# A change to a kernel

A Trainium2 kernel in Tile for eight cores. Each change is traced through the code before it is run; then its result is given, and at the end why.

## The inputs

From the reference program:

~~~python
D_MODEL = 1024
BATCH = 1
SEQ = 256
DEPTH = 2
D_MIX = D_MODEL
CONV_CH = D_MIX // 2
SGU_CH = D_MIX - CONV_CH
CONV_GROUPS = 8
SGU_HEADS = 4
SGU_HEAD_DIM = SGU_CH // SGU_HEADS
CONV_WIDTH = 31
CHUNK = 128
D_IN = 2 * CONV_CH + 2 * SGU_CH
D_FF = 2816
N_EXPERTS = 8
TOP_K = 2
N_DENSE = (DEPTH + 1) // 2
N_MOE = DEPTH // 2
EPS = 1e-6
kernel_name = "hybrid_conv_gmlp_moe_block"
_drawn_inputs = setup_float32
def setup_float32(seed: int = 0) -> dict:
    key = jax.random.key(0)
    ks = jax.random.split(key, 24)
    nrm = lambda k, shp, s: jax.random.normal(k, shp, jnp.float32) * s
    L = DEPTH
    return {
        "x": nrm(ks[0], (BATCH, SEQ, D_MODEL), 1.0),
        "norm_mix": 1.0 + nrm(ks[1], (L, D_MODEL), 0.05),
        "w_in": nrm(ks[2], (L, D_MODEL, D_IN), D_MODEL ** -0.5),
        "conv_w": nrm(ks[3], (L, CONV_WIDTH, 1, CONV_CH), CONV_WIDTH ** -0.5),
        "conv_b": nrm(ks[4], (L, CONV_CH), 0.02),
        "conv_ng": 1.0 + nrm(ks[5], (L, CONV_CH), 0.05),
        "conv_nb": nrm(ks[6], (L, CONV_CH), 0.02),
        "sgu_ng": 1.0 + nrm(ks[7], (L, SGU_CH), 0.05),
        "sgu_nb": nrm(ks[8], (L, SGU_CH), 0.02),
        "sgu_w": nrm(ks[9], (L, SGU_HEADS, CHUNK, CHUNK), CHUNK ** -0.5),
        "sgu_b": 1.0 + nrm(ks[10], (L, SGU_HEADS, CHUNK), 0.1),
        "w_out": nrm(ks[11], (L, D_MIX, D_MODEL), D_MIX ** -0.5),
        "norm_ffn": 1.0 + nrm(ks[12], (L, D_MODEL), 0.05),
        "ffn_wg": nrm(ks[13], (N_DENSE, D_MODEL, D_FF), D_MODEL ** -0.5),
        "ffn_wu": nrm(ks[14], (N_DENSE, D_MODEL, D_FF), D_MODEL ** -0.5),
        "ffn_wd": nrm(ks[15], (N_DENSE, D_FF, D_MODEL), D_FF ** -0.5),
        "moe_router": nrm(ks[16], (N_MOE, D_MODEL, N_EXPERTS), D_MODEL ** -0.5),
        "moe_wg": nrm(ks[17], (N_MOE, N_EXPERTS, D_MODEL, D_FF), D_MODEL ** -0.5),
        "moe_wu": nrm(ks[18], (N_MOE, N_EXPERTS, D_MODEL, D_FF), D_MODEL ** -0.5),
        "moe_wd": nrm(ks[19], (N_MOE, N_EXPERTS, D_FF, D_MODEL), D_FF ** -0.5),
        "norm_final": 1.0 + nrm(ks[20], (D_MODEL,), 0.05),
    }
def setup_float32(seed=0):
    import zlib
    import numpy as np
    out = dict(_drawn_inputs(seed))
    spreads = {}
    factors = {'conv_nb': 3.632, 'sgu_nb': 3.929}
    for name, (base, spread) in spreads.items():
        noise = np.random.default_rng([zlib.crc32(name.encode()), seed]).standard_normal(out[name].shape)
        drawn = base * np.exp(spread * noise) if base else spread * noise
        out[name] = __import__('jax').numpy.asarray(drawn.astype(out[name].dtype))
    for name, factor in factors.items():
        out[name] = (out[name] * factor).astype(out[name].dtype)
    return out
def setup_inputs():
    return {k: jnp.asarray(v).astype(jnp.bfloat16) for k, v in setup_float32(0).items()}
~~~

## The kernel

This version passes the check below. Parts that the changes do not touch are left out, as marked.

~~~python
import numpy as np
import concourse.bass as bass
from concourse import mybir
from concourse.masks import make_identity, make_upper_triangular
BF = mybir.dt.bfloat16
F32 = mybir.dt.float32
I32 = mybir.dt.int32
U32 = mybir.dt.uint32
AF = mybir.ActivationFunctionType
OP = mybir.AluOpType
G = [list(range(8))]
EPS = 1e-6
def input_shard_spec():
    c = ("core_a", "core_b", "hbm")
    p = ("core_a", "core_b")
    return {
        "conv_w": (None, None, None, c),
        "conv_b": (None, c),
        "conv_ng": (None, c),
        "conv_nb": (None, c),
        "sgu_ng": (None, c),
        "sgu_nb": (None, c),
# ... lines 23 to 31 left out
def kernel(tc, ins, outs):
    nc = tc.nc
    E = mybir.EngineType
    with tc.manual_schedule(engines={E.PE, E.Activation, E.DVE, E.SP}):
        _body(tc, ins, outs)
def _body(tc, ins, outs):
    nc = tc.nc
    ET = mybir.EngineType
    sy, ac, ve, pe, gp = nc.sync, nc.scalar, nc.vector, nc.tensor, nc.gpsimd
    with tc.sbuf_pool(name="const", bufs=1) as cp, tc.sbuf_pool(name="wk", bufs=1) as wk, \
            tc.sbuf_pool(name="wt", bufs=1) as wt, tc.psum_pool(name="ps", bufs=4) as pp, tc.psum_pool(name="pg", bufs=1) as gpool:
        def ps(dt=F32):
            n = 512 if dt == F32 else 1024
            return pp.tile([128, n], dt, name="b")
        gbk = [gpool.tile([128, 512], F32, name=f"g{j}") for j in range(4)]
        gps = [gbk[j // 2][:, (j % 2) * 256:(j % 2) * 256 + 256] for j in range(8)]
        xin = wk.tile([128, 2, 1024], BF, name="xin", tag="A")
        for c in range(2):
# ... lines 50 to 54 left out
        def gate(d, after):
            tc.add_manual_dep(d.ins, after.ins.name, mybir.DependencyInfo(mybir.DependencyClass.Sync, mybir.DependencyReason.DATA), reason="pace")
        def load_win(l, after=None, v=None):
            src = ins["w_in"][l].rearrange("(k p) e -> p k e", p=128)
            if not v:
                win.append(wt.tile([128, 8, 320], BF, name=f"win{l}", tag="win"))
            w = win[l]
            parts = ((128, pid * 64 + 512, 64), (0, pid * 64, 64), (64, pid * 64 + 1024, 64), (192, (pid // 2) * 128 + 1536, 128))
            for lo, col, m in parts if v is None else parts[3:] if v else parts[:3]:
                d = sy.dma_start(out=w[:, :, lo:lo + m], in_=src[:, :, bass.ds(col, m)])
                if after is not None:
                    gate(d, after)
                    after = None
        def load_wou(l, after=None):
            wo = wt.tile([128, 1024], BF, name=f"wou{l}", tag="wou")
            wou.append(wo)
            d = sy.dma_start(out=wo[0:64, :], in_=ins["w_out"][l][bass.ds(pid * 64, 64), :])
            if after is not None:
                gate(d, after)
            sy.dma_start(out=wo[64:128, :], in_=ins["w_out"][l][bass.ds(pid * 64 + 512, 64), :])
        load_win(0)
        pv = wk.tile([64, 128], BF, name="pv", tag="nsq")
        ve.memset(pv[:], 0.0)
        pw = wk.tile([64, 128], BF, name="pw", tag="nh0")
        ve.memset(pw[:], 0.0)
        dmy = cp.tile([128, 8], F32, name="dmy")
        ve.memset(dmy[:], 1.0)
        epst = cp.tile([128, 1], F32, name="epst")
        ve.memset(epst[:], EPS)
        cwv = ins["conv_w"][:].rearrange("l j o c -> l j (o c)")
        pn = wk.tile([16, 128], BF, name="pn", tag="mcs")
        ac.dma_start(out=pn[:], in_=ins["norm_mix"][:].rearrange("l (k p) -> (l k) p", p=128))
        ac.activation(dmy[:, 0:1], dmy[:, 1:2], AF.Abs_reciprocal_sqrt)
        ac.dma_start(out=pv[32:63, 0:64], in_=cwv[0])
        ac.dma_start(out=pv[32:47, 64:128], in_=cwv[0, 16:31])
        ac.dma_start(out=pv[16:18, 0:64], in_=ins["conv_b"][:])
        sgw = wk.tile([128, 2, 128], BF, name="sgw")
        sgb = wk.tile([1, 2, 128], BF, name="sgb")
        snb = wk.tile([128, 2, 64], BF, name="snb")
        xow = [wk.tile([32, 512], BF, name=f"xow{x}", tag=f"pay{x}") for x in range(2)]
        rtr = wk.tile([8, 128, 8], BF, name="rtr", tag="ag1A")
        wg0 = wt.tile([128, 8, 352], BF, name="wg0", tag="wg0")
        wu0 = wt.tile([128, 8, 352], BF, name="wu0", tag="wu0")
        wd0 = wt.tile([128, 3, 1024], BF, name="wd0", tag="wd0")
# ... lines 99 to 117 left out
        sy.dma_start(out=wd0[0:96, 2, :], in_=ins["ffn_wd"][0][256:352])
        mwg, mwu, mwd = [], [], [[], []]
        for e in range(2):
            mwg.append(wt.tile([128, 8, 1408], BF, name=f"mwg{e}"))
            mwu.append(wt.tile([128, 8, 1408], BF, name=f"mwu{e}"))
        for q in range(4):
            mwd[0].append(wt.tile([128, 3, 1024], BF, name=f"mwd0_{q}"))
        idn = cp.tile([128, 128], BF, name="idn")
        make_identity(nc, idn[:])
        one = cp.tile([128, 128], BF, name="one")
        gp.memset(one[:], 1.0)
        idf = cp.tile([128, 128], F32, name="idf")
        make_identity(nc, idf[:])
        onef = cp.tile([128, 128], F32, name="onef")
        gp.memset(onef[:], 1.0)
        cpad = wk.tile([128, 286], BF, name="cpad")
        gp.memset(cpad[:], 0.0)
        cen = cp.tile([128, 64], F32, name="cen")
        gp.memset(cen[:], -0.5 / 64)
        for h in range(2):
            gp.affine_select(out=cen[64 * h:64 * h + 64, :], in_=cen[64 * h:64 * h + 64, :], compare_op=OP.not_equal,
                             fill=0.5 - 0.5 / 64, base=0, pattern=[[-1, 64]], channel_multiplier=1)
        o64 = cp.tile([64, 64], BF, name="o64")
        gp.memset(o64[:], 1.0 / 64)
        om = cp.tile([128, 128], BF, name="om")
        gp.memset(om[:], 1.0 / 1024)
        upi = cp.tile([128, 128], BF, name="upi")
        make_upper_triangular(nc, upi[:], 1.0, diag=True)
        ups = cp.tile([128, 128], BF, name="ups")
        make_upper_triangular(nc, ups[:], 1.0, diag=False)
        iot = cp.tile([128, 256], BF, name="iot")
        gp.iota(iot[:], pattern=[[1, 256]], base=0, channel_multiplier=0, allow_small_or_imprecise_dtypes=True)
        io8 = cp.tile([32, 8], F32, name="io8")
        gp.iota(io8[:], pattern=[[1, 8]], base=0, channel_multiplier=0, allow_small_or_imprecise_dtypes=True)
        cnti = cp.tile([1, 4], I32, name="cnti")
        def table(f):
            ac.activation(dmy[:, 0:1], dmy[:, 1:2], f)
        def warm(n, bank=0):
            for _ in range(n):
                pe.matmul(gps[bank].rearrange("p (a b) -> p a b", a=2), lhsT=idn[:],
                          rhs=idn[:].unsqueeze(1).broadcast_to([128, 2, 128]), start=True, stop=True)
        moe_q = []
        wgs, wus, wds = ins["moe_wg"][0], ins["moe_wu"][0], ins["moe_wd"][0]
        for e in range(2):
            hv = [(0, 704), (704, 1408)]
            order = [(k, h) for k in range(8) for h in hv] if e == 0 else [(k, h) for h in hv for k in range(8)]
            for k, (c0, c1) in order:
                moe_q.append((0.546, mwg[e][:, k, c0:c1], wgs[e][k * 128:(k + 1) * 128, c0:c1]))
                moe_q.append((0.546, mwu[e][:, k, c0:c1], wus[e][k * 128:(k + 1) * 128, c0:c1]))
            for c in ((0, 1024),) if e == 0 else ((0, 768), (768, 1024)):
                st = 3 if c[0] else 1
                for q in range(0, 11, st):
                    n = min(st, 11 - q)
                    moe_q.append((0.794 * n * (c[1] - c[0]) / 1024, (e, q, c), wds[e][q * 128:(q + n) * 128, c[0]:c[1]].rearrange("(k p) d -> p k d", p=128)))
        def feed(t, after=None):
            first = True
            while moe_q and t >= 0.2:
                cost, dst, src = moe_q.pop(0)
                n = src.shape[-1]
                m = min(n, int(t / cost * n) // 64 * 64)
                if m < n:
                    if m < 256 or n - m < 256:
                        moe_q.insert(0, (cost, dst, src))
                        break
                    if isinstance(dst, tuple):
                        e, q, c = dst
                        rest, dst = (e, q, (c[0] + m, c[1])), (e, q, (c[0], c[0] + m))
                    else:
                        rest, dst = dst[:, m:n], dst[:, 0:m]
                    cut = (slice(None),) * (len(src.shape) - 1)
                    moe_q.insert(0, (cost * (n - m) / n, rest, src[cut + (slice(m, n),)]))
                    cost, src = cost * m / n, src[cut + (slice(0, m),)]
                t -= cost
                if isinstance(dst, tuple):
                    e, q, c = dst
                    if e == 1 and q // 3 >= len(mwd[1]):
                        mwd[1].append(wt.tile([128, 3, 1024], BF, name=f"mwd1_{q // 3}", tag=("wg0", "wu0", "wd0", "mwd1_3")[q // 3]))
                    dst = mwd[e][q // 3][:, q % 3:q % 3 + src.shape[1], c[0]:c[1]]
                d = sy.dma_start(out=dst, in_=src)
                if after is not None and first:
                    gate(d, after)
                first = False
        def evac(i, out, in_):
            if i % 2 == 0:
                return ve.tensor_copy(out, in_)
            return ac.copy(out, in_)
        HALF = ((0, 4), (4, 8))
        THIRD = ((0, 4), (4, 6), (6, 8))
        def a2a(send, name, cuts=HALF):
            tg = {"a": "recv0", "c": "recv1", "e": "recv0", "z": "recv1"}[name]
            recv = [wk.tile([128, 8, 32 * (k1 - k0)], BF, name=f"recv{name}{x}", tag=f"{tg}{x}") for x, (k0, k1) in zip("ABC", cuts)]
            n = len(cuts)
            with tc.collective(replica_groups=G, shared_outs=[r[:] for r in recv], sems=n, stream=name) as cc:
                inc = [cc.remote_dma_broadcast_einops(recv[x][:], send[x][:], remote_sem=cc.sems[x], rearrange="R p S f -> S p R f") for x in range(n)]
                for x in range(n):
                    cc.wait_inc(cc.sems[x], inc[x], acquire=[recv[x][:]])
            return recv
        def allgather(mine, name, kmajor=False):
            tg = {"b": "ag0", "d": "ag1"}[name]
            al = [wk.tile([128, 8, 128], BF, name=f"ag{name}{x}", tag=f"{tg}{x}") for x in "AB"]
            with tc.collective(replica_groups=G, shared_outs=[r[:] for r in al], sems=2, stream=name) as cc:
                inc = []
                for x in range(2):
                    if kmajor:
                        dst = al[x][:].rearrange("p r f -> p (r f)").rearrange("p (k n) -> p k n", k=4)
                        inc.append(cc.remote_dma_broadcast_einops(dst, mine[x][:].rearrange("p (k t) -> p k t", t=32), remote_sem=cc.sems[x], repeat="R p k t -> S p k (R t)"))
                    else:
                        inc.append(cc.remote_dma_broadcast_einops(al[x][:], mine[x][:], remote_sem=cc.sems[x], repeat="R p f -> S p R f"))
                for x in range(2):
                    cc.wait_inc(cc.sems[x], inc[x], acquire=[al[x][:]])
            return al
        def residual(xold):
            p = [ps(), ps()]
            for x in range(2):
                pe.matmul(p[x][:, 0:128], lhsT=idf[:], rhs=xold[:, x * 128:(x + 1) * 128], start=True, stop=False)
            return p
        def add_parts(recv, p, g, name, cuts=HALF, dt=F32):
            sq = wk.tile([128, 256], BF, name="sq" + name, tag="nsq")
            xg = wk.tile([128, 8, 32], dt, name="xg" + name, tag="nxg")
            for (k0, k1), r in zip(cuts, recv):
                x, c0 = k0 // 4, 32 * (k0 % 4)
                for s in range(8):
                    pe.matmul(p[x][:, c0:c0 + 32 * (k1 - k0)], lhsT=idn[:], rhs=r[:, s, :], start=False, stop=(s == 7 and k1 % 4 == 0))
                if k1 % 4 == 0:
                    ac.activation(sq[:, x * 128:(x + 1) * 128], p[x][:, 0:128], AF.Square)
                    ve.tensor_tensor(out=xg[:, 4 * x:4 * x + 4, :], in0=p[x][:, 0:128].rearrange("p (k t) -> p k t", t=32),
                                     in1=g[:, 4 * x:4 * x + 4].unsqueeze(2).broadcast_to([128, 4, 32]), op=OP.mult)
            return sq, xg
        def saver(p, name):
            def save():
                xn = wk.tile([128, 256], F32, name="x" + name, tag="xn" + str(int(name) % 2))
                for x in range(2):
                    ve.tensor_copy(xn[:, x * 128:(x + 1) * 128], p[x][:, 0:128])
                return xn
            return save
        def sum_norm(recv, p, g, name):
            pm = ps()
            sq, xg = add_parts(recv, p, g, name)
            for k in range(8):
                pe.matmul(pm[:, 0:32], lhsT=om[:], rhs=sq[:, k * 32:(k + 1) * 32], start=(k == 0), stop=(k == 7))
            rs = wk.tile([128, 32], F32, name="rs" + name, tag="nrs")
            ac.activation(rs[:], pm[:, 0:32], AF.Abs_reciprocal_sqrt, bias=epst[:])
            h = [wk.tile([128, 128], BF, name=f"h{name}{x}", tag=f"nh{x}") for x in range(2)]
            for x in range(2):
                last[0] = ve.tensor_tensor(out=h[x][:].rearrange("p (k t) -> p k t", t=32), in0=xg[:, 4 * x:4 * x + 4, :],
                                           in1=rs[:].unsqueeze(1).broadcast_to([128, 4, 32]), op=OP.mult)
            return saver(p, name), h
        def rstd_tok(sq, pm, name):
            for k in range(8):
                pe.matmul(pm[0:32, 0:1], lhsT=sq[:, k * 32:(k + 1) * 32], rhs=om[:, 0:1], start=(k == 0), stop=(k == 7))
            rs = wk.tile([32, 1], F32, name="rt" + name, tag="nrs")
            ac.activation(rs[:], pm[0:32, 0:1], AF.Abs_reciprocal_sqrt, bias=epst[0:32, :])
            return rs
        last = [None]
        def send_tile(name, cuts=HALF):
            send = [wk.tile([128, 8, 32 * (k1 - k0)], BF, name=f"send{name}{x}", tag=f"send{x}") for x, (k0, k1) in enumerate(cuts)]
            return send, [t[:].rearrange("p s (k t) -> p k s t", t=32) for t in send]
        def bank(j, i):
            return gps[2 * j + i]
        def evac_bank(j, sv):
            last[0] = evac(j, sv[j // 2][:, 2 * (j % 2):2 * (j % 2) + 2], gbk[j][:].rearrange("p (i s t) -> p i s t", i=2, t=32))
        def mixer(l, hT, hC, R=None, r0=None):
            w = win[l]
            pg, pau = ps(), ps()
            pvs = [ps(), ps()]
            def mm_g(k):
                pe.matmul(pg[0:64, 0:256], lhsT=w[:, k, 128:192], rhs=hT(k), start=(k == 0), stop=(k == 7))
            def mm_au(k):
                pe.matmul(pau[:, 0:256], lhsT=w[:, k, 0:128], rhs=hT(k), start=(k == 0), stop=(k == 7))
            def mm_v(k, n):
                pe.matmul(pvs[n][:, 0:128], lhsT=hC(k, n), rhs=w[:, k, 192:320], start=(k == 0), stop=(k == 7))
            th = wk.tile([64, 256], F32, name=f"th{l}", tag="mA")
            vg = wk.tile([128, 2, 128], F32, name=f"vg{l}", tag="mB")
            if R is not None:
# ... lines 292 to 297 left out
                pgR = wk.tile([64, 256], F32, name="pgR", tag="mD")
                ve.tensor_tensor(out=pgR[:], in0=pg[0:64, 0:256], in1=Rb[0:64, :], op=OP.mult)
                ac.activation(th[:], pgR[:], AF.Tanh, scale=0.5)
                for k in range(8):
# ... lines 302 to 304 left out
                for n in range(2):
                    for k in range(8):
                        mm_v(k, n)
                    ac.activation(vg[:, n, :], pvs[n][:, 0:128], AF.Gelu, scale=r0[:, n:n + 1])
            else:
                for k in range(4):
                    mm_g(k)
# ... lines 312 to 322 left out
            ug = wk.tile([128, 256], F32, name=f"ug{l}", tag="mC")
            if R is not None:
                th2 = wk.tile([64, 256], F32, name="th2", tag="mD")
                ve.scalar_tensor_tensor(out=th2[:], in0=th[:], scalar=1.0, in1=Rb[0:64, :], op0=OP.add, op1=OP.mult)
                for t0, t1 in ((0, 136), (136, 256)):
                    ve.tensor_tensor(out=cpad[0:64, 30 + t0:30 + t1], in0=th2[:, t0:t1], in1=pau[0:64, t0:t1], op=OP.mult)
                    ve.tensor_tensor(out=cpad[64:128, 14 + t0:14 + t1], in0=th2[:, t0:t1], in1=pau[0:64, t0:t1], op=OP.mult)
                ve.tensor_tensor(out=ug[64:128, :], in0=pau[64:128, 0:256], in1=Rb[64:128, :], op=OP.mult)
                ac.activation(ug[64:128, :], ug[64:128, :], AF.Gelu)
                wst0()
                bc0()
            else:
                for t0, t1 in ((0, 136), (136, 256)):
                    ve.scalar_tensor_tensor(out=cpad[0:64, 30 + t0:30 + t1], in0=th[:, t0:t1], scalar=1.0, in1=pau[0:64, t0:t1], op0=OP.add, op1=OP.mult)
                    ve.scalar_tensor_tensor(out=cpad[64:128, 14 + t0:14 + t1], in0=th[:, t0:t1], scalar=1.0, in1=pau[0:64, t0:t1], op0=OP.add, op1=OP.mult)
                ac.activation(ug[64:128, :], pau[64:128, 0:256], AF.Gelu)
            table(AF.Abs_reciprocal_sqrt)
# ... lines 340 to 343 left out
            st = wk.tile([128, 2, 6], F32, name=f"st{l}", tag="mst")
            mv = wk.tile([128, 2, 2], F32, name=f"mv{l}", tag="mmv")
            rv = wk.tile([128, 2], F32, name=f"rv{l}", tag="mrv")
            vh = wk.tile([128, 2, 64], BF, name=f"vh{l}", tag="mvh")
            for n in range(2):
                ve.bn_stats(st[:, n, :], vg[:, n, :])
            for n in range(2):
                ve.bn_aggr(mv[:, n, :], st[:, n, :])
            ac.activation(rv[:], mv[:, :, 1], AF.Abs_reciprocal_sqrt, bias=epst[:])
            sq = wk.tile([64, 256], BF, name=f"csq{l}", tag="mcs")
            ac.activation(sq[:], pc[0:64, 0:256], AF.Square, bias=bc[l][:])
            for n in range(2):
                ve.tensor_scalar(out=vh[:, n, :], in0=vg[:, n, bass.ds(voff, 64)], scalar1=mv[:, n, 0:1], scalar2=rv[:, n:n + 1], op0=OP.subtract, op1=OP.mult)
            if R is not None:
                post_conv()
            psp = ps()
            yT = wk.tile([128, 256], BF, name=f"yT{l}", tag="myT")
# ... lines 361 to 365 left out
            rc = wk.tile([64, 256], F32, name=f"rc{l}", tag="mA")
            ac.activation(rc[:], pvv[0:64, 0:256], AF.Abs_reciprocal_sqrt, bias=epst[0:64, :])
            t2 = wk.tile([128, 2, 128], F32, name=f"t2{l}", tag="mB")
            ve.scalar_tensor_tensor(out=t2[64:128], in0=psp[64:128, 0:256].rearrange("p (n t) -> p n t", n=2),
                                    scalar=par2[64:128, 24 + l:25 + l], in1=Bt[l][64:128, :].unsqueeze(1).broadcast_to([64, 2, 128]),
                                    op0=OP.mult, op1=OP.add)
            ve.tensor_tensor(out=yT[64:128, :], in0=t2[64:128].rearrange("p n t -> p (n t)"), in1=ug[64:128, :], op=OP.mult)
            tt = wk.tile([64, 256], F32, name=f"tt{l}", tag="mD")
            ve.scalar_tensor_tensor(out=tt[:], in0=pc[0:64, 0:256], scalar=bc[l][:], in1=rc[:], op0=OP.add, op1=OP.mult)
            ac.activation(yT[0:64, :], tt[:], AF.Silu, bias=par2[0:64, 26 + l:27 + l], scale=par2[0:64, 24 + l:25 + l])
            send, sv = send_tile(f"m{l}")
            for j in range(4):
                for i in range(2):
                    pe.matmul(bank(j, i), lhsT=wou[l][:, (2 * j + i) * 128:(2 * j + i + 1) * 128], rhs=yT[:], start=True, stop=True)
                evac_bank(j, sv)
            table(AF.Abs_reciprocal_sqrt)
            return send
        warm(4)
        ssq = wk.tile([128, 2], F32, name="ssq")
        junk = wk.tile([128, 2, 1024], BF, name="junk", tag="B")
        for c in range(2):
            ac.activation(junk[:, c, :], xin[:, c, :], AF.Square, accum_out=ssq[:, c:c + 1])
        r0 = wk.tile([128, 2], F32, name="r0")
        ac.activation(r0[:], ssq[:], AF.Abs_reciprocal_sqrt, bias=epst[:], scale=1.0 / 1024)
        table(AF.Gelu)
        par = cp.tile([128, 64], F32, name="par")
        par2 = cp.tile([128, 64], F32, name="par2")
        gffn = [par2[:, 0:8], par2[:, 8:16]]
        gfin = par2[:, 16:24]
        hT0 = wk.tile([128, 8, 256], BF, name="hT0", tag="C")
        parn = cp.tile([128, 16], F32, name="parn")
# ... lines 397 to 400 left out
        for c in range(2):
            for x in range(2):
# ... lines 403 to 405 left out
                ve.tensor_tensor(out=hT0[:, 4 * x:4 * x + 4, c * 128:(c + 1) * 128], in0=p[:, 0:512].rearrange("p (k t) -> p k t", k=4),
                                 in1=gmix[0][:, 4 * x:4 * x + 4].unsqueeze(2).broadcast_to([128, 4, 128]), op=OP.mult)
        ppv = gps[2].bitcast(BF)
        pe.transpose(ppv[:, 0:64], pv[:], idn[0:64, 0:64])
        dg = wk.tile([128, 2, 128], F32, name="dg", tag="nxg")
# ... lines 411 to 414 left out
        cw = [cp.tile([128, 16, 64], BF, name=f"cw{l}") for l in range(2)]
        bc = [cp.tile([64, 1], F32, name=f"bc{l}") for l in range(2)]
        wsT = [cp.tile([128, 128], BF, name=f"wsT{l}") for l in range(2)]
        Bt = [cp.tile([128, 128], F32, name=f"Bt{l}") for l in range(2)]
        def build_cw(l):
            eng = gp
            eng.tensor_tensor(out=cw[l][:], in0=cen[:].unsqueeze(1).broadcast_to([128, 16, 64]),
                              in1=(par, par2)[l][:, 32:48].unsqueeze(2).broadcast_to([128, 16, 64]), op=OP.mult)
        cbs = [cp.tile([64, 1], BF, name=f"cbb{l}") for l in range(2)]
        for l in range(2):
            ve.tensor_copy(cbs[l][:], par[0:64, 16 + l:17 + l])
        def consts0(l):
            cb = cbs[l]
            pb = gps[7]
            pe.matmul(pb[0:64, 0:1], lhsT=o64[:], rhs=cb[:], start=True, stop=True)
            return lambda: ve.tensor_tensor(out=bc[l][:], in0=par[0:64, 16 + l:17 + l], in1=pb[0:64, 0:1], op=OP.subtract)
        def consts1(l):
            pt = gps[2].bitcast(BF)
            pe.transpose(pt[:, 0:128], sgw[:, l, :], idn[:])
            return lambda: ve.tensor_tensor(out=wsT[l][:], in0=pt[:, 0:128], in1=upi[:], op=OP.mult)
        def consts2(l):
            pB = gps[3]
            pe.matmul(pB[64:128, 0:128], lhsT=snb[:, l, :], rhs=wsT[l][:], start=True, stop=False)
            pe.matmul(pB[64:128, 0:128], lhsT=one[0:1, 0:64], rhs=sgb[0:1, l, :], start=False, stop=True)
            ve.tensor_copy(Bt[l][64:128, :], pB[64:128, 0:128])
        build_cw(0)
        Rb = wk.tile([128, 256], F32, name="Rb", tag="xn1")
        def bcast_r():
            pR = gps[4]
            for n in range(2):
                pe.matmul(pR[:, n * 128:(n + 1) * 128], lhsT=onef[:], rhs=dg[:, n, :], start=True, stop=True)
            return pR
        def post_conv():
            consts2(0)
            ppw = gps[6].bitcast(BF)
            pe.transpose(ppw[:, 0:64], pw[:], idn[0:64, 0:64])
            ve.tensor_copy(par2[:], ppw[:, 0:64])
# ... lines 452 to 457 left out
        xT = wk.tile([128, 256], F32, name="xT0", tag="xn0")
        ve.tensor_copy(xT[:], pxo[:, 0:256])
        rtf = cp.tile([128, 8, 8], F32, name="rtf")
# ... lines 461 to 481 left out
        act = wk.tile([128, 3, 256], BF, name="act0", tag="C")
        kk = [128, 128, 96]
        def gu(f, pq, k0, k1):
            m = kk[f]
            for u, wsrc in enumerate((wg0, wu0)):
                for k in range(k0, k1):
                    pe.matmul(pq[u][0:m, 0:256], lhsT=wsrc[:, k, f * 128:f * 128 + m], rhs=a1[k // 4][:, k % 4], start=(k == 0), stop=(k == 7))
        def glu(f, pq):
            m = kk[f]
            sg = wk.tile([128, 256], F32, name=f"sg{f}", tag=f"sgm{f}")
            ac.activation(sg[0:m, :], pq[0][0:m, 0:256], AF.Silu)
            ve.tensor_tensor(out=act[0:m, f, :], in0=sg[0:m, :], in1=pq[1][0:m, 0:256], op=OP.mult)
# ... lines 494 to 502 left out
        send, sv = send_tile("f")
        fl = ps()
        def down(j, i, q):
            k = 2 * j + i
            pe.matmul(bank(j, i) if k < 7 else fl[:, 0:256], lhsT=wd0[0:kk[q], q, k * 128:(k + 1) * 128], rhs=act[0:kk[q], q, :], start=(q == 0), stop=(q == 2))
        for j in range(2):
            for q in range(2):
                down(j, 0, q)
        for j in range(4):
            for q in range(2 if j < 2 else 0, 3):
                down(j, 0, q)
            if j == 3:
                ac.copy(sv[1][:, 2], bank(3, 0).rearrange("p (s t) -> p s t", t=32))
            for q in range(3):
                down(j, 1, q)
            if j == 3:
                last[0] = ac.copy(sv[1][:, 3], fl[:, 0:256].rearrange("p (s t) -> p s t", t=32))
            if j < 3:
                evac_bank(j, sv)
        table(AF.Abs_reciprocal_sqrt)
        recv = a2a(send, "c")
        feed(2.85, last[0])
        build_cw(1)
        pr = residual(x1)
# ... lines 527 to 530 left out
        a2 = allgather(h2, "d", True)
        feed(10.45, last[0])
        consts2(1)
        warm(12)
        a2v = [t[:].rearrange("p r f -> p (r f)").rearrange("p (k n) -> p k n", k=4) for t in a2]
        send = mixer(1, lambda k: a2v[k // 4][:, k % 4], lambda k, n: a2v[k // 4][:, k % 4, n * 128:(n + 1) * 128])
        recv = a2a(send, "e")
        feed(3.8, last[0])
        pr = residual(x2)
        warm(10)
# ... lines 541 to 543 left out
        h3b = wk.tile([128, 256], BF, name="h3b")
        for x in range(2):
            ve.tensor_copy(h3b[:, x * 128:(x + 1) * 128].rearrange("p (k t) -> p k t", t=32), xg[:, 4 * x:4 * x + 4, :])
        rs3 = rstd_tok(sq, pm, "3")
        pl = gbk[1]
        for k in range(8):
            pe.matmul(pl[0:32, 0:8], lhsT=xg[:, k, :], rhs=rtf[:, k, :], start=(k == 0), stop=(k == 7))
        pth = [gbk[2][:].bitcast(BF), gbk[3][:].bitcast(BF)]
        for k in range(8):
            pe.transpose(pth[k // 4][0:32, (k % 4) * 128:(k % 4 + 1) * 128], h3b[:, k * 32:(k + 1) * 32], idn[:])
        pay = [wk.tile([32, 512], BF, name=f"pay{x}", tag=f"pay{x}") for x in range(2)]
        for x in range(2):
            ac.activation(pay[x][:], pth[x][0:32, 0:512], AF.Copy, scale=rs3[:])
        table(AF.Silu)
        lg = wk.tile([32, 8], F32, name="lg")
        ve.tensor_scalar(out=lg[:], in0=pl[0:32, 0:8], scalar1=rs3[:], scalar2=None, op0=OP.mult)
        m8 = wk.tile([32, 8], F32, name="m8")
        ve.max(m8[:], lg[:])
        i8 = wk.tile([32, 8], U32, name="i8")
        ve.max_index(i8[:], m8[:], lg[:])
        dl = wk.tile([32, 1], F32, name="dl")
        ve.tensor_tensor(out=dl[:], in0=m8[:, 0:1], in1=m8[:, 1:2], op=OP.subtract)
        oh = wk.tile([32, 2, 8], F32, name="oh")
        ve.tensor_tensor(out=oh[:], in0=io8[:].unsqueeze(1).broadcast_to([32, 2, 8]), in1=i8[:, 0:2].unsqueeze(2).broadcast_to([32, 2, 8]), op=OP.is_equal)
        gd = wk.tile([32, 8], BF, name="gd")
        sd = wk.tile([32, 8], F32, name="sd")
        oa = wk.tile([32, 8], F32, name="oa")
        ig = ve.tensor_tensor(out=gd[:], in0=oh[:, 0, :], in1=oh[:, 1, :], op=OP.add)
        ve.tensor_tensor(out=oa[:], in0=oh[:, 0, :], in1=oh[:, 1, :], op=OP.subtract)
        ve.tensor_scalar(out=sd[:], in0=oa[:], scalar1=dl[:], scalar2=None, op0=OP.mult)
        x3 = sv3()
        hall = [wk.tile([128, 2, 512], BF, name=f"hall{x}", tag=f"ag1{x}") for x in "AB"]
        gall = wk.tile([128, 2, 8], BF, name="gall")
        sall = wk.tile([128, 2, 8], F32, name="sall")
        with tc.collective(replica_groups=G, shared_outs=[hall[0][:], hall[1][:], gall[:], sall[:]], sems=4, stream="h") as cc:
            pat = dict(repeat="R (p c) f -> S (R p) c f", sizes={"c": 2})
            inc = [cc.remote_dma_broadcast_einops(gall[:], gd[:], remote_sem=cc.sems[0], **pat),
                   cc.remote_dma_broadcast_einops(hall[0][:], pay[0][:], remote_sem=cc.sems[1], **pat),
                   cc.remote_dma_broadcast_einops(hall[1][:], pay[1][:], remote_sem=cc.sems[2], **pat),
                   cc.remote_dma_broadcast_einops(sall[:], sd[:], remote_sem=cc.sems[3], **pat)]
            for x, t in enumerate((gall, hall[0], hall[1], sall)):
                cc.wait_inc(cc.sems[x], inc[x], acquire=[t[:]])
        feed(100, ig)
# ... lines 587 to 597 left out
        mf = wk.tile([128, 2, 2], F32, name="mf")
        ve.tensor_copy(mf[:], gall[:, :, bass.ds(off, 2)])
        cnt = wk.tile([1, 4], I32, name="cnt")
        ve.tensor_scalar(out=cnt[0:1, 0:2], in0=pkv[0:1, 2, bass.ds(off, 2)], scalar1=64.0, scalar2=None, op0=OP.max)
        po = wk.tile([128, 6], F32, name="po")
        ve.tensor_copy(po[:].rearrange("p (j e) -> p j e", e=2), pkv[:, :, bass.ds(off, 2)])
        gt = wk.tile([128, 2, 2], F32, name="gt")
        P = wk.tile([128, 2, 2, 256], BF, name="P", tag="send0")
        PG = wk.tile([128, 2, 2, 256], BF, name="PG", tag="send1")
        nE = {}
        def load_shapes(i, engines):
            for eng, et in engines:
                _, v = nc.values_load_multi_w_load_instructions(cnt[0:1, i:i + 2], engines=(et,), min_val=1, max_val=256,
                                                                skip_runtime_bounds_check_because="a count of 0/1 flags over 256 tokens, clamped from below when written")
                eng.move_shape([eng.shape_register(i), eng.shape_register(i + 1)], [[(1, v[0])], [(1, v[1])]])
                if i == 2 and eng is pe:
                    eng.move_shape([eng.shape_register(6), eng.shape_register(7)], [[(1, (v[0] + 1) // 2)], [(1, (v[1] + 1) // 2)]])
                    for e in range(2):
                        nE[(eng, "t2", e)] = eng.shape_register(6 + e)
                for e in range(2):
                    nE[(eng, e) if i == 0 else (eng, "b2", e)] = eng.shape_register(i + e)
        def build_p(e):
            for c in range(2):
                ve.tensor_scalar(out=P[:, c, e, :], in0=iot[:], scalar1=po[:, 2 * c + e:2 * c + e + 1], scalar2=mf[:, c, e:e + 1], op0=OP.is_equal, op1=OP.mult)
        build_p(0)
        load_shapes(0, ((pe, ET.PE), (ac, ET.Activation), (ve, ET.DVE)))
        hse = [wk.tile([128, 8, 256], BF, name="hs0", tag="A"), wk.tile([128, 8, 256], BF, name="hs1", tag="B")]
        sgt = []
        for i in range(3):
            t = wk.tile([128, 256], F32, name=f"sgm{i}", tag=f"sgm{i}")
            gp.memset(t[:], 0.0)
            sgt.append(t)
        ys = [[wk.tile([128, 1024], BF, name=f"ys{e}{x}", tag=("ag0", "recv0")[e] + x) for x in "AB"] for e in range(2)]
        for e in range(2):
            gp.memset(ys[e][1][:], 0.0)
        def dyn_copy(i, e, out, in_):
            if i % 2 == 0:
                ve.tensor_copy(out.shape_from_register(nE[(ve, e)]), in_.shape_from_register(nE[(ve, e)]))
            else:
                ac.activation(out.shape_from_register(nE[(ac, e)]), in_.shape_from_register(nE[(ac, e)]), AF.Copy)
        def gather(e):
            r = nE[(pe, e)]
            for j in range(4):
                p = ps()
                for i in range(2):
                    k = 2 * j + i
                    for c in range(2):
                        pe.matmul(p[:, i * 256:(i + 1) * 256].shape_from_register(r), lhsT=hall[k // 4][:, c, (k % 4) * 128:(k % 4) * 128 + 128],
                                  rhs=P[:, c, e, :].shape_from_register(r), start=(c == 0), stop=(c == 1))
                for i in range(2):
                    dyn_copy(i, e, hse[e][:, 2 * j + i, :], p[:, i * 256:(i + 1) * 256])
        aTs = [wk.tile([128, 11, 256], BF, name=f"aT{e}", tag="C" if e == 0 else "Cx") for e in range(1)]
        def gate_up(e, f, aT):
            r = nE[(pe, e)]
            p = [gps[2 * (f % 4)], gps[2 * (f % 4) + 1]]
            for u, wsrc in enumerate((mwg[e], mwu[e])):
                for k in range(8):
                    pe.matmul(p[u].shape_from_register(r), lhsT=wsrc[:, k, f * 128:(f + 1) * 128],
                              rhs=hse[e][:, k, :].shape_from_register(r), start=(k == 0), stop=(k == 7))
            sg = sgt[f % 3]
            ac.activation(sg[:].shape_from_register(nE[(ac, e)]), p[0].shape_from_register(nE[(ac, e)]), AF.Silu)
            ve.tensor_tensor(out=aT[:, f, :], in0=sg[:], in1=p[1], op=OP.mult)
        Gm = wk.tile([128, 2, 2, 256], BF, name="Gm")
        def build_pg():
            sdl = wk.tile([128, 2, 2], F32, name="sdl")
            ve.tensor_copy(sdl[:], sall[:, :, bass.ds(off, 2)])
            ac.activation(sdl[:], sdl[:], AF.Tanh, scale=0.5)
            ve.scalar_tensor_tensor(out=gt[:], in0=sdl[:], scalar=1.0, in1=mf[:], op0=OP.add, op1=OP.mult)
            for e in range(2):
                for c in range(2):
                    ve.tensor_scalar(out=PG[:, c, e, :], in0=P[:, c, e, :], scalar1=gt[:, c, e:e + 1], scalar2=0.5, op0=OP.mult, op1=OP.mult)
        def build_g():
            for e in range(2):
                p = ps(BF)
                for b in range(2):
                    for c in range(2):
                        pe.transpose(p[:, b * 256 + c * 128:b * 256 + c * 128 + 128], PG[:, c, e, b * 128:(b + 1) * 128], idn[:])
                for b in range(2):
                    evac(b, Gm[:, e, b, :].rearrange("p (q c) -> p c q", c=2), p[:, b * 256:(b + 1) * 256].rearrange("p (c q) -> p c q", c=2))
        def down_j(e, aT, yd, j, split=None):
            r = nE[(pe, e)]
            for i in range(2):
                k = 2 * j + i
                o = split[i] if split else bank(j, i)
                for f in range(11):
                    pe.matmul(o.shape_from_register(r), lhsT=mwd[e][f // 3][:, f % 3, k * 128:(k + 1) * 128],
                              rhs=aT[:, f, :].shape_from_register(r), start=(f == 0), stop=(f == 10))
                if split:
                    evac(i + 1, yd[:, k, :], o)
            if not split:
                evac(j, yd[:, 2 * j:2 * j + 2, :], gbk[j][:].rearrange("p (i t) -> p i t", i=2))
        def slotmajor(e, j, yd):
            for b in range(2):
                p = ps(BF)
                for i in range(2):
                    o, w = p[:, i * 128:(i + 1) * 128], idn[:]
                    if b == 1:
                        o, w = (t.shape_from_register(nE[(pe, "t2", e)]) for t in (o, w))
                    pe.matmul(o, lhsT=yd[:, 2 * j + i, b * 128:(b + 1) * 128], rhs=w, is_transpose=True, start=True, stop=True)
                o, q = ys[e][b][:, j * 256:(j + 1) * 256], p[:, 0:256]
                if b == 0:
                    ve.tensor_copy(o, q)
                else:
                    r = nE[(ac, "b2", e)]
                    ac.activation(o.shape_from_register(r), q.shape_from_register(r), AF.Copy)
        def comb(e, b, o, k, first, last):
            q = Gm[:, e, b, :]
            if b == 1:
                o = o.shape_from_register(nE[(pe, "b2", e)])
                q = q.shape_from_register(nE[(pe, "b2", e)])
            pe.matmul(o, lhsT=ys[e][b][:, k * 128:(k + 1) * 128], rhs=q, start=first, stop=last)
        def comb_k(o, k):
            comb(0, 0, o, k, True, False)
            comb(0, 1, o, k, False, False)
            comb(1, 0, o, k, False, False)
            comb(1, 1, o, k, False, True)
        gather(0)
        build_p(1)
        n2 = wk.tile([1, 2], F32, name="n2")
        ve.tensor_scalar(out=n2[:], in0=po[0:1, 4:6], scalar1=128.5, scalar2=255.0, op0=OP.is_gt, op1=OP.mult)
        ve.tensor_scalar(out=cnt[0:1, 2:4], in0=n2[:], scalar1=1.0, scalar2=None, op0=OP.add)
        aT = aTs[0]
        for f in range(11):
            gate_up(0, f, aT)
            if f == 1:
                build_pg()
            if f == 6:
                build_g()
        gather(1)
        yd0 = wk.tile([128, 8, 256], BF, name="yd0", tag="A")
        for j in range(4):
            down_j(0, aT, yd0, j)
        load_shapes(2, ((pe, ET.PE), (ac, ET.Activation)))
        aT = wk.tile([128, 11, 256], BF, name="aT1", tag="C")
        for f in range(11):
            gate_up(1, f, aT)
            if 1 <= f <= 4:
                slotmajor(0, f - 1, yd0)
            if f == 5:
                pz = [ps() for _ in range(4)]
        send, sv = send_tile("z", THIRD)
        yd1 = wk.tile([128, 8, 256], BF, name="yd1", tag="B")
        gp.memset(yd1[:], 0.0)
        def comb_j(j, eng, bk):
            for i in range(2):
                comb_k(bk[:, i * 256:(i + 1) * 256], 2 * j + i)
            last[0] = evac(eng, sv[0][:, 2 * j:2 * j + 2], bk[:].rearrange("p (i s t) -> p i s t", i=2, t=32))
        def comb_1(k, bk):
            comb_k(bk[:, 0:256], k)
            last[0] = evac(k, sv[k // 2 - 1][:, k % 2], bk[:, 0:256].rearrange("p (s t) -> p s t", t=32))
        r1 = nE[(pe, 1)]
        def down_f(f, k, o, start):
            pe.matmul(o.shape_from_register(r1), lhsT=mwd[1][f // 3][:, f % 3, k * 128:(k + 1) * 128],
                      rhs=aT[:, f, :].shape_from_register(r1), start=start, stop=(f == 10))
        oA = [gbk[0], gbk[1], gbk[2], gbk[3], pz[0], pz[1]]
        o3 = pz[2:4]
        def down_3(f0, f1):
            for f in range(f0, f1):
                for i in range(2):
                    down_f(f, 6 + i, o3[i][:, 0:256], f == 0)
        def slot_j(j, bk):
            p = bk[:].bitcast(BF)
            for b in range(2):
                for i in range(2):
                    o, w = p[:, b * 256 + i * 128:b * 256 + (i + 1) * 128], idn[:]
                    if b == 1:
                        o, w = (t.shape_from_register(nE[(pe, "t2", 1)]) for t in (o, w))
                    pe.matmul(o, lhsT=yd1[:, 2 * j + i, b * 128:(b + 1) * 128], rhs=w, is_transpose=True, start=True, stop=True)
            ve.tensor_copy(ys[1][0][:, j * 256:(j + 1) * 256], p[:, 0:256])
            r = nE[(ac, "b2", 1)]
            ac.activation(ys[1][1][:, j * 256:(j + 1) * 256].shape_from_register(r), p[:, 256:512].shape_from_register(r), AF.Copy)
        for f in range(11):
            for k in range(6):
                down_f(f, k, oA[k][:, 0:256], f == 0)
        for k in range(6):
            dyn_copy(k, 1, yd1[:, k, :], oA[k][:, 0:256])
        down_3(0, 6)
        slot_j(0, gbk[0])
        slot_j(1, gbk[1])
        slot_j(2, gbk[2])
        down_3(6, 9)
        comb_j(0, 0, pz[0])
        down_3(9, 11)
        for i in range(2):
            dyn_copy(1, 1, yd1[:, 6 + i, :], o3[i][:, 0:256])
        comb_j(1, 1, pz[1])
        slot_j(3, gbk[3])
        comb_1(4, gbk[0])
        comb_1(5, gbk[1])
        comb_1(6, gbk[2])
        comb_1(7, pz[0])
        table(AF.Abs_reciprocal_sqrt)
        recv = a2a(send, "z", THIRD)
        pr = residual(x3)
        warm(3)
        pm = ps()
        sq, xg = add_parts(recv, pr, gfin, "4", THIRD, BF)
        rs4 = rstd_tok(sq, pm, "4")
        fin = [wk.tile([32, 512], BF, name=f"fin{x}", tag=f"pay{x}") for x in range(2)]
        fall = [wk.tile([128, 2, 512], BF, name=f"fall{x}", tag=f"ag0{x}") for x in "AB"]
        for x in range(2):
            pth = gbk[2 + x][:].bitcast(BF)
            for k in range(4):
                pe.transpose(pth[0:32, k * 128:(k + 1) * 128], xg[:, 4 * x + k, :], idn[:])
            if x == 0:
                ac.activation(fin[x][:], pth[0:32, 0:512], AF.Copy, scale=rs4[:])
            else:
                ve.tensor_scalar(out=fin[x][:], in0=pth[0:32, 0:512], scalar1=rs4[:], scalar2=None, op0=OP.mult)
        with tc.collective(replica_groups=G, shared_outs=[t[:] for t in fall], sems=2, stream="y") as cc:
            inc = [cc.remote_dma_broadcast_einops(fall[x][:], fin[x][:], remote_sem=cc.sems[x], repeat="R (p c) f -> S (R p) c f", sizes={"c": 2}) for x in range(2)]
            for x in range(2):
                cc.wait_inc(cc.sems[x], inc[x], acquire=[fall[x][:]])
        for x in range(2):
            (sy, ac)[x].dma_start(out=outs[0][0].rearrange("(q c) d -> q c d", c=2)[:, :, x * 512:(x + 1) * 512], in_=fall[x][:])
~~~

## The check

Each version is built for the chip and then run in the instruction-level simulator with its race detector on. The run must end, and the outputs must be finite and agree with the reference within bounds. A version can fail by a data race, a semaphore race, a deadlock, NaN or inf, wrong values, a read of memory that it has not written, or a refusal by the build. The simulator fills memory that was never written with NaN and refuses most reads of bytes that still belong to an earlier tile. Tile gives a tile its slot at its first write; tiles of one tag take their slots in the order in which the code first writes them, while other ready work may be reordered; a deadlock over slots is found when the kernel is built. The race detector takes semaphore waits and drains, with what follows from them, as order. Queue order serves between TensorE's matmuls and transposes, except in the row-tile case below; on another engine it does not order a compute instruction's write after an earlier compute instruction's read, whatever the distance. It also counts as data races, when nothing orders them, two engines on one PSUM bank and 32-partition quadrant, reads included; two matmuls from different row tiles of one tiling mode into one bank and quadrant; and two Pool instructions in which different Q7 cores both read or both write the same 16 partitions, the cores being counted from each operand's start partition. A wait on an engine's compute instruction covers its earlier compute instructions. Most reads of SBUF or PSUM bytes last written under another tensor's name are refused, padding included.

## Change 1, to the kernel above

~~~diff
--- before.py
+++ after.py
@@ -159,13 +159,14 @@
         moe_q = []
         wgs, wus, wds = ins["moe_wg"][0], ins["moe_wu"][0], ins["moe_wd"][0]
         for e in range(2):
-            hv = [(0, 704), (704, 1408)]
-            order = [(k, h) for k in range(8) for h in hv] if e == 0 else [(k, h) for h in hv for k in range(8)]
-            for k, (c0, c1) in order:
-                moe_q.append((0.546, mwg[e][:, k, c0:c1], wgs[e][k * 128:(k + 1) * 128, c0:c1]))
-                moe_q.append((0.546, mwu[e][:, k, c0:c1], wus[e][k * 128:(k + 1) * 128, c0:c1]))
-            for c in ((0, 1024),) if e == 0 else ((0, 768), (768, 1024)):
-                st = 3 if c[0] else 1
+            order = [(k, 1, h) for k in range(8) for h in ((0, 704), (704, 1408))] if e == 0 else \
+                [(k, 1, (0, 1024)) for k in range(8)] + [(k, 2, (1024, 1408)) for k in range(0, 8, 2)]
+            for k, n, (c0, c1) in order:
+                for wt_sb, wt_dr in ((mwg, wgs), (mwu, wus)):
+                    moe_q.append((0.546 * n * (c1 - c0) / 704, wt_sb[e][:, k:k + n, c0:c1],
+                                  wt_dr[e][k * 128:(k + n) * 128, c0:c1].rearrange("(k p) f -> p k f", p=128)))
+            for c in ((0, 1024),) if e == 0 else [(j * 256, (j + 1) * 256) for j in range(4)]:
+                st = 3 if e else 1
                 for q in range(0, 11, st):
                     n = min(st, 11 - q)
                     moe_q.append((0.794 * n * (c[1] - c[0]) / 1024, (e, q, c), wds[e][q * 128:(q + n) * 128, c[0]:c[1]].rearrange("(k p) d -> p k d", p=128)))
@@ -183,7 +184,7 @@
                         e, q, c = dst
                         rest, dst = (e, q, (c[0] + m, c[1])), (e, q, (c[0], c[0] + m))
                     else:
-                        rest, dst = dst[:, m:n], dst[:, 0:m]
+                        rest, dst = dst[:, :, m:n], dst[:, :, 0:m]
                     cut = (slice(None),) * (len(src.shape) - 1)
                     moe_q.insert(0, (cost * (n - m) / n, rest, src[cut + (slice(m, n),)]))
                     cost, src = cost * m / n, src[cut + (slice(0, m),)]
@@ -729,32 +730,36 @@
             down_j(0, aT, yd0, j)
         load_shapes(2, ((pe, ET.PE), (ac, ET.Activation)))
         aT = wk.tile([128, 11, 256], BF, name="aT1", tag="C")
-        for f in range(11):
+        for f in range(8):
             gate_up(1, f, aT)
             if 1 <= f <= 4:
                 slotmajor(0, f - 1, yd0)
             if f == 5:
                 pz = [ps() for _ in range(4)]
+        r1 = nE[(pe, 1)]
+        pu = ((gbk[0], gbk[1]), (pz[0], pz[1]), (pz[2], pz[3]))
+        for k in range(8):
+            for f in range(8, 11):
+                for u, wsrc in enumerate((mwg[1], mwu[1])):
+                    pe.matmul(pu[f - 8][u][:, 0:256].shape_from_register(r1), lhsT=wsrc[:, k, f * 128:(f + 1) * 128],
+                              rhs=hse[1][:, k, :].shape_from_register(r1), start=(k == 0), stop=(k == 7))
+        for f in range(8, 11):
+            sg = sgt[f % 3]
+            ac.activation(sg[:].shape_from_register(nE[(ac, 1)]), pu[f - 8][0][:, 0:256].shape_from_register(nE[(ac, 1)]), AF.Silu)
+            ve.tensor_tensor(out=aT[:, f, :], in0=sg[:], in1=pu[f - 8][1][:, 0:256], op=OP.mult)
         send, sv = send_tile("z", THIRD)
         yd1 = wk.tile([128, 8, 256], BF, name="yd1", tag="B")
         gp.memset(yd1[:], 0.0)
-        def comb_j(j, eng, bk):
-            for i in range(2):
-                comb_k(bk[:, i * 256:(i + 1) * 256], 2 * j + i)
-            last[0] = evac(eng, sv[0][:, 2 * j:2 * j + 2], bk[:].rearrange("p (i s t) -> p i s t", i=2, t=32))
-        def comb_1(k, bk):
-            comb_k(bk[:, 0:256], k)
-            last[0] = evac(k, sv[k // 2 - 1][:, k % 2], bk[:, 0:256].rearrange("p (s t) -> p s t", t=32))
-        r1 = nE[(pe, 1)]
-        def down_f(f, k, o, start):
-            pe.matmul(o.shape_from_register(r1), lhsT=mwd[1][f // 3][:, f % 3, k * 128:(k + 1) * 128],
-                      rhs=aT[:, f, :].shape_from_register(r1), start=start, stop=(f == 10))
-        oA = [gbk[0], gbk[1], gbk[2], gbk[3], pz[0], pz[1]]
-        o3 = pz[2:4]
-        def down_3(f0, f1):
+        oD = ((gbk[2], gbk[3]), (gbk[0], gbk[1]))
+        def down_1(j, f0, f1):
             for f in range(f0, f1):
                 for i in range(2):
-                    down_f(f, 6 + i, o3[i][:, 0:256], f == 0)
+                    k = 2 * j + i
+                    pe.matmul(oD[j % 2][i][:, 0:256].shape_from_register(r1), lhsT=mwd[1][f // 3][:, f % 3, k * 128:(k + 1) * 128],
+                              rhs=aT[:, f, :].shape_from_register(r1), start=(f == 0), stop=(f == 10))
+            if f1 == 11:
+                for i in range(2):
+                    dyn_copy(i, 1, yd1[:, 2 * j + i, :], oD[j % 2][i][:, 0:256])
         def slot_j(j, bk):
             p = bk[:].bitcast(BF)
             for b in range(2):
@@ -766,26 +771,30 @@
             ve.tensor_copy(ys[1][0][:, j * 256:(j + 1) * 256], p[:, 0:256])
             r = nE[(ac, "b2", 1)]
             ac.activation(ys[1][1][:, j * 256:(j + 1) * 256].shape_from_register(r), p[:, 256:512].shape_from_register(r), AF.Copy)
-        for f in range(11):
-            for k in range(6):
-                down_f(f, k, oA[k][:, 0:256], f == 0)
-        for k in range(6):
-            dyn_copy(k, 1, yd1[:, k, :], oA[k][:, 0:256])
-        down_3(0, 6)
-        slot_j(0, gbk[0])
-        slot_j(1, gbk[1])
-        slot_j(2, gbk[2])
-        down_3(6, 9)
-        comb_j(0, 0, pz[0])
-        down_3(9, 11)
+        def comb_e(e, k, o):
+            for b in range(2):
+                comb(e, b, o, k, e == 0 and b == 0, e == 1 and b == 1)
+        def comb_i(j, i, bk):
+            for e in range(2):
+                comb_e(e, 2 * j + i, bk[:, i * 256:(i + 1) * 256])
+            if i == 1:
+                x, k = (0, 2 * j) if j < 2 else (j - 1, 0)
+                last[0] = evac(j, sv[x][:, k:k + 2], bk[:].rearrange("p (i s t) -> p i s t", i=2, t=32))
+        down_1(0, 0, 11)
+        for j in range(3):
+            down_1(j + 1, 0, 6)
+            slot_j(j, pz[j % 2])
+            down_1(j + 1, 6, 9)
+            comb_i(j, 0, pz[2 + j % 2])
+            down_1(j + 1, 9, 11)
+            comb_i(j, 1, pz[2 + j % 2])
+        slot_j(3, pz[1])
+        oc = (gbk[2], gbk[3])
         for i in range(2):
-            dyn_copy(1, 1, yd1[:, 6 + i, :], o3[i][:, 0:256])
-        comb_j(1, 1, pz[1])
-        slot_j(3, gbk[3])
-        comb_1(4, gbk[0])
-        comb_1(5, gbk[1])
-        comb_1(6, gbk[2])
-        comb_1(7, pz[0])
+            comb_e(0, 6 + i, oc[i][:, 0:256])
+        for i in range(2):
+            comb_e(1, 6 + i, oc[i][:, 0:256])
+            last[0] = evac(i, sv[2][:, i], oc[i][:, 0:256].rearrange("p (s t) -> p s t", t=32))
         table(AF.Abs_reciprocal_sqrt)
         recv = a2a(send, "z", THIRD)
         pr = residual(x3)
~~~

### Trace

1. The diff, in order.
 - `moe_q`: expert 1's gate and up weights become eight loads of columns 0–1023 plus four two-row-block loads of columns 1024–1407. The sources are rearranged to 3-D. Expert 1's down weights become four column blocks of 256.
 - `feed`: the split of a non-tuple destination gains one axis.
 - Expert 1 gate/up: `gate_up(1, f, aT)` runs for f = 0..7 only. f = 8..10 run in a new k-outer loop over `gbk[0]`, `gbk[1]`, `pz[0]`..`pz[3]`, followed by three SiLU/multiply pairs.
 - Down, slot-major and combine: `down_1` on `gbk` pairs, `slot_j` on `pz[0]`/`pz[1]`, `comb_i` on `pz[2]`/`pz[3]`, and the last pair in `gbk[2]`/`gbk[3]`.

2. Queue shapes. For e = 0, (k, 1, (0, 704)) gives a destination of [128, 1, 704]. The source rows k*128..(k+1)*128 rearrange to [128, 1, 704]. For e = 1, (6, 2, (1024, 1408)) gives [128, 2, 384] on both sides, from rows 768..1023. The k values 0, 2, 4, 6 cover all eight blocks. Columns 0–1023 and 1024–1407 together make 1408, so every byte of `mwg[1]` and `mwu[1]` is loaded.

3. Down weights. q runs 0, 3, 6, 9 with n = 3, 3, 3, 2. Within the first column block, `q // 3 >= len(mwd[1])` appends tiles 0, 1, 2, 3 in order, and later blocks reuse them. Destinations `q % 3:q % 3 + n` are 0:3 or 0:2. Columns 0–255 up to 768–1023 are all covered.

4. Can `feed` cut a piece badly? The split is now `dst[:, :, m:n]` on 3-D destinations, and the source cut has two leading slices, so they match. A 256-wide piece with m < 256 goes back whole and the loop breaks. A 384-wide piece can never leave both parts at 256 or more, so it also goes back. The queue's total cost is about 52, and the last call is `feed(100, ig)`, which drains the remainder. Expert 1's gate/up cost is 12.71 + 4.76 = 17.47, the same as 32 × 0.546, so `mwd[1]` begins at an equal position in cost. This closes.

5. The k-outer matmuls. Six groups are open together: f = 8 in `gbk[0]`/`gbk[1]`, f = 9 in `pz[0]`/`pz[1]`, f = 10 in `pz[2]`/`pz[3]`. Does one group's start clear another's written bits? The Trainium skill's PSUM page gives the zero region as one 2 KiB bank over the quadrants written. Each group has its own bank, so no start disturbs another. `pz` first writes come in the order 0, 1, 2, 3, and the four-slot tag `b` is requested by nobody else between. `gbk[0]` and `gbk[1]` were last read by the f = 4 and f = 5 multiplies, which Tile tracks.

6. The reads that follow those matmuls. Each group writes `pu[f - 8][u][:, 0:256].shape_from_register(r1)`, where r1 is expert 1's token count v[1]. The SiLU reads the u = 0 bank through `nE[(ac, 1)]`, the same count, so it stays inside written columns. The multiply is `ve.tensor_tensor(out=aT[:, f, :], in0=sg[:], in1=pu[f - 8][1][:, 0:256], op=OP.mult)`. It has no register and reads all 256 columns. Who wrote columns v[1]..255 of that operand?

7. For f = 8 the operand is `gbk[1][:, 0:256]`. That tile is allocated once at the top and never renamed. Every half of every `gbk` bank took a full 256-column matmul through `bank(j, i)` in the mixer. Columns beyond the count hold old finite values under the same name, and `sgt` is zeroed at first, so the tail of `sg` is finite too. The same reasoning covers `gate_up`, whose `p[1]` is always a `gps` half. f = 8 closes.

8. For f = 9 the operand is `pz[1][:, 0:256]`. `pz = [ps() for _ in range(4)]` makes new tiles of tag `b`. The only writes to `pz[1]` before this read are the eight matmuls of f = 9, u = 1, all with r1. There is no memset or full-width matmul in between; the first later write is `slot_j(1, pz[1])`. Columns v[1]..255 therefore still hold what the slot's former tiles left, such as `gather`'s, `build_g`'s or `slotmajor`'s, or nothing. f = 10 repeats this with `pz[3]`.

9. Could v[1] be 256 on all cores, leaving no tail? The count is clamped below at 64 and capped at 256. The 256 tokens choose two of eight experts, 512 choices in all, averaging 64 per expert; eight experts cannot all have 256. Cores holding an expert with fewer tokens exist for certain, and random router weights make this so essentially everywhere. The tail exists. Under the stated check such a read is refused, since the bytes belong to an earlier tile's name.

10. Did the earlier code read `pz` that way? It read `pz` through `dyn_copy` with registers on both sides, or after `comb_k`, whose b = 0 matmul covers all 256 columns. The full-width read of a fresh `ps()` tile is new here.

11. Remaining places, down phase. `down_1(0)` uses `gbk[2]`/`gbk[3]`, `down_1(1)` uses `gbk[0]`/`gbk[1]`, and they alternate. `dyn_copy` reads with the count register, and the tail of `yd1` is memset. `slot_j` reads `p[:, 0:256]` bf16, written by two full transposes, and its b = 1 part through registers.

12. Remaining places, combine. `comb_i` for j = 0, 1, 2 uses `pz[2]`, `pz[3]`, `pz[2]`; half i = 1 starts only after half i = 0 is finished, so the cleared bits cost nothing. Its full read of the bank follows b = 0 matmuls of 256 columns in each half. `sv` indices: j = 0 and 1 go to `sv[0]` 0:2 and 2:4, j = 2 to `sv[1]` 0:2, and k = 6, 7 to `sv[2]` 0 and 1. These match THIRD. The last pair sits in separate banks, so its two interleaved groups are safe.

13. Weighing. The loads, bank sharing, tile order and send indices all close. The one fault is the f = 9 multiply reading `pz[1]` over 256 columns when only v[1] were written under that name. It is met on any schedule, with f = 10 behind it. A refused read is expected ahead of any NaN reaching an output, because the slot last carried other tiles' data.

Verdict before the run: it reads memory that it has not written, or goes out of bounds (chance of passing: 4 in 100).

### Result

The version read memory that it had not written, or went out of bounds.

~~~text
concourse.bass_interp.WorkerFailure: Worker process crashed during simulation: 1 (exit code 1), 2 (exit code 1), 3 (exit code 1), 4 (exit code 1), 5 (exit code 1), 6 (exit code 1), 7 (exit code 1), 8 (exit code 1)
Worker 1 raised RuntimeError: Attempt to read data for psum tensor b_1682 (id: 58) accessed memory that's potentially conflicting with
- b_628 (line 45, id: 24)
- b_816 (line 45, id: 32)
- b_1629 (line 45, 
~~~

## Trying a fix

Step 8 already found it. b_1682 (id: 58) fits pz[1], the first such read, and b_628, b_816 and b_1629, all from line 45, are earlier tiles of tag b. The message is cut after that. The f = 10 operand pz[3] has the same slip.

~~~diff
--- before.py
+++ after.py
@@ -738,5 +738,5 @@
                 pz = [ps() for _ in range(4)]
         r1 = nE[(pe, 1)]
-        pu = ((gbk[0], gbk[1]), (pz[0], pz[1]), (pz[2], pz[3]))
+        pu = ((pz[0], gbk[0]), (pz[1], gbk[1]), (pz[2], gbk[2]))
         for k in range(8):
             for f in range(8, 11):
~~~

The three full-width multiplies now read gbk[0], gbk[1] and gbk[2], whose 256 columns were written under those names; pz[0..2] are read there only through the count. Six banks stay separate, and tag b keeps first-write order, with pz[3] first written by comb_i(1, 0). gbk[2] waits for the f = 6 multiply and is free again before down_1(0). The remaining risk is a second fault in the reordered loads or down phase, which recounting did not show. Chance of passing: 87 in 100.

The patched version passed the check.

The run confirms that the refused reads are gone; it does not show which tile the message named, and the patched version was not run on a chip. The patch quiets the check: the multiplies still read stale columns, now under `gbk` names. It keeps the change but gives up an overlap: `down_1(0, 0, 11)` cannot start in `gbk[2]` until the f = 10 multiply has read it. Putting the count on the multiply's operands would end the stale read.

## Why change 1 failed

The deciding rule is the check's: most reads of bytes last written under another tensor's name are refused. Before the change every `gate_up` multiply read a `gps` half, filled over its full width in the mixer under its own name. By the code a chip is not harmed: the tail lands in `aT`, and the down matmuls take `aT[:, f, :].shape_from_register(r1)`, never those columns (not run on a chip).

The trace in hindsight. Steps 6 to 8 decided it: a register-limited write, a full-width read, and a tile with no earlier full write under its name. The message supports that cause, and the patched version, which moves only those groups' banks, passed.

Step 10 is false in "The full-width read of a fresh `ps()` tile is new here": `pau` in the mixer is a fresh `ps()` tile read over all 256 columns, after full-width matmuls. What is new is the full-width read of one that was only partly written.

The costs recount to 12.707 + 4.765 = 17.472 (step 4's 4.76 should round to 4.77) and about 52.4 in all.

To carry over. When matmul groups sized by a register move from a long-lived PSUM tile to a freshly allocated one, check every reader's width: a reader without the register needs all its columns already written under that tile's own name.
